# A change to a kernel

A Trainium2 kernel in Tile. Each change is traced through the code before it is run; then its result is given, and at the end why.

## The inputs

From the reference program:

~~~python
D_MODEL = 1024
BATCH = 1
SEQ = 256
DEPTH = 2
N_EVEN = (DEPTH + 1) // 2
N_ODD = DEPTH // 2
DN_ALPHA = (2.0 * DEPTH) ** 0.25
DN_BETA = (8.0 * DEPTH) ** -0.25
LN_EPS = 1e-5
NEG = -1e30
Q_BLOCK = 128
GM_WIDTH = D_MODEL // 2
GM_GROUPS = 4
GM_GROUP_DIM = GM_WIDTH // GM_GROUPS
GM_CHUNK = 128
MLA_HEADS = 8
MLA_NOPE = 64
MLA_ROPE = 32
MLA_V = 64
MLA_Q_RANK = D_MODEL // 4
MLA_KV_RANK = D_MODEL // 8
ROPE_BASE = 10000.0
AB_IN = 2 * GM_WIDTH + MLA_Q_RANK + MLA_KV_RANK + MLA_ROPE
AB_MIX = GM_WIDTH + MLA_HEADS * MLA_V
AB_SPLITS = (GM_WIDTH, 2 * GM_WIDTH, 2 * GM_WIDTH + MLA_Q_RANK,
             2 * GM_WIDTH + MLA_Q_RANK + MLA_KV_RANK)
NSA_HEADS = 16
NSA_GROUPS = 2
NSA_HPG = NSA_HEADS // NSA_GROUPS
NSA_DH = 64
NSA_CMP_LEN = 32
NSA_CMP_STRIDE = 16
NSA_CMP_HIDDEN = 256
NSA_SEL_LEN = 64
NSA_TOPK = 8
NSA_SEL_QBLOCK = 64
NSA_WINDOW = 512
NSA_BRANCHES = 3
NSA_KV = NSA_GROUPS * NSA_DH
C_MIX = NSA_HEADS * NSA_DH
NSA_FORCE = 1e4
MOE_GROUPS = 4
TOP_K = 2
def setup_inputs(seed=0):
    out = dict(first_inputs(seed))
    for name, value in second_inputs(seed + 1).items():
        if name != "x":
            out[name + "_2"] = value
    return out
def setup_inputs(seed=0):
    import zlib
    import numpy as np
    out = dict(_drawn_inputs(seed))
    spreads = {}
    factors = {'ab_gm_ln_b': 3.218,
     'ab_mla_q_norm': 4.335,
     'c_gate_b': 2.726,
     'mlstm_b_i_2': 45.608,
     'mlstm_norm_w_2': 3.019,
     'norm_xattn_w_2': 8.0,
     'norm_mem_w_2': 3.113,
     'norm_final_w_2': 8.411}
    for name, (base, spread) in spreads.items():
        noise = np.random.default_rng([zlib.crc32(name.encode()), seed]).standard_normal(out[name].shape)
        drawn = base * np.exp(spread * noise) if base else spread * noise
        out[name] = __import__('jax').numpy.asarray(drawn.astype(out[name].dtype))
    for name, factor in factors.items():
        out[name] = (out[name] * factor).astype(out[name].dtype)
    return out
~~~

## The kernel

This version passes the check below. Parts that the changes do not touch are left out, as marked.

~~~python
import itertools
import math
from contextlib import ExitStack, contextmanager
import numpy as np
import concourse.bass as bass
import concourse.tile as tile
from concourse import mybir
F32 = mybir.dt.float32
F32R = mybir.dt.float32r
BF = mybir.dt.bfloat16
I32 = mybir.dt.int32
U32 = mybir.dt.uint32
# ... lines 13 to 16 left out
D = 1024
# ... lines 18 to 120 left out
def _prepare(inp):
# ... lines 122 to 160 left out
    def units(gate, up, down):
        n, u = gate.shape[0], gate.shape[2] // 256
# ... lines 163 to 171 left out
    def ff(x):
        return x.reshape((-1,) + x.shape[-2:])
# ... lines 174 to 226 left out
class Builder:
    def __init__(self, tc, ctx, aps, out):
        self.tc, self.nc, self.a, self.out = tc, tc.nc, aps, out
        nc = self.nc
        self.const = ctx.enter_context(tc.tile_pool(name="const", bufs=1))
        self.state = ctx.enter_context(tc.tile_pool(name="state", bufs=1))
        self.ring = ctx.enter_context(tc.tile_pool(name="ring", bufs=RING))
        self.psum = ctx.enter_context(tc.tile_pool(name="ps", bufs=8, space=bass.MemoryType.PSUM))
        self.row = ctx.enter_context(tc.tile_pool(name="row", bufs=3))
        self.tmp = ctx.enter_context(tc.tile_pool(name="tmp", bufs=2))
# ... lines 237 to 243 left out
        first = [("ab_in", 0, k0, ks, 416) for k0, ks in _slots(D, 416)]
        self.early[first[0]] = self.load(*first[0])
        nc.sync.dma_start(self.x[:, 1, :], aps["x"][128:256, :])
        for f in first[1:]:
# ... lines 248 to 250 left out
        self.identb = self.const.tile([128, 128], BF, name="identb")
        nc.vector.tensor_copy(self.identb, self.ident)
        self.identr = self.const.tile([128, 128], F32R, name="identr")
        nc.vector.tensor_copy(self.identr, self.ident)
        self.mnegb = self.const.tile([128, 128], BF, name="mnegb")
        nc.vector.tensor_copy(self.mnegb, self.c("mneg"))
        self.trib = self.const.tile([128, 128], BF, name="trib")
        nc.vector.tensor_tensor(self.trib, self.c("low"), self.ident, op=OP.subtract)
        self.onesb = self.const.tile([128, 128], BF, name="onesb")
# ... lines 260 to 272 left out
    def bank(self, *shape, dt=F32):
        n = 1
        for d in shape:
            n *= d
        t = self.psum.tile([128, 512], F32, name="ps")
        v = t[:, :n]
        if len(shape) == 2:
            v = v.rearrange("p (a b) -> p a b", a=shape[0])
        elif len(shape) == 3:
            v = v.rearrange("p (a b c) -> p a b c", a=shape[0], b=shape[1])
        return v
# ... lines 284 to 290 left out
    def copy(self, dst, src, scale=1.0):
        self.flip ^= 1
        if self.flip:
            return self.nc.scalar.activation(dst, src, AF.Copy, scale=scale)
# ... lines 295 to 297 left out
    def copy_act(self, dst, src):
        return self.nc.scalar.activation(dst, src, AF.Copy)
    def split(self, h, l, src):
        return [self.nc.scalar.activation(h, src, AF.Copy),
                self.nc.vector.tensor_tensor(l, src, h.bitcast(F32), op=OP.subtract)]
    def rsqrt(self, v, shape, name="rs"):
        nc = self.nc
        y = self.tmp.tile([128] + shape, F32, name=name)
        t = self.tmp.tile([128] + shape, F32, name=name + "t")
        nc.vector.tensor_scalar(y.bitcast(I32), v.bitcast(I32), -0.5, 1597463007.0,
                                op0=OP.mult, op1=OP.add)
        for _ in range(3):
# ... lines 310 to 313 left out
    def rsqrt1(self, v, name):
        nc = self.nc
        y = self.tmp.tile([128, 1], F32, name=name)
        t = self.tmp.tile([128, 1], F32, name=name + "t")
# ... lines 318 to 340 left out
    def load_split(self, name, b, ks0=None, after=None):
        K, blocks = DENSE[name]
        nb = blocks[b]
        for k0, ks in _slots(K, nb):
            if ks0 not in (None, k0):
                continue
            w = self.load(name, b, k0, ks, nb)
            for p0 in range(0, ks, 2):
                n = min(2, ks - p0)
                h = self.spl.tile([128, 1024], F32R, name="wh")[:, :n * nb].rearrange(
                    "p (k n) -> p k n", k=n)
                lo = self.spl.tile([128, 1024], F32R, name="wl")[:, :n * nb].rearrange(
                    "p (k n) -> p k n", k=n)
                with self.behind(after and after(k0 + p0)):
                    self.split(h, lo, w[:, p0:p0 + n, :])
                for k in range(n):
                    yield k0 + p0 + k, h[:, k, :], lo[:, k, :]
    def mm3(self, ps, xt, k, t, wh, wl, first, last):
        mm = self.nc.tensor.matmul
        xh, xl = xt
        mm(ps, xh[:, k, t], wh, start=first, stop=False)
        mm(ps, xh[:, k, t], wl, start=False, stop=False)
        mm(ps, xl[:, k, t], wh, start=False, stop=last)
    def dense_a(self, xt, name, b):
        K, blocks = DENSE[name]
        nb, kt = blocks[b], K // 128
        ps = [self.bank(nb) for _ in range(2)]
        for k, wh, wl in self.load_split(name, b):
            for i in range(2):
                self.mm3(ps[i], xt, k, slice(i * 128, (i + 1) * 128), wh, wl, k == 0, k == kt - 1)
        return ps
    def dense_t(self, xt, name, b, ready):
        K, blocks = DENSE[name]
        nb, kt = blocks[b], K // 128
        after = ready(0)
        ws = list(self.load_split(name, b, after=lambda k: after[0] if k < FIRST else after[1]))
        for i in range(2):
            if i:
                ready(i)
            ps = self.bank(nb)
            for k, wh, wl in ws:
                self.mm3(ps, xt, k, slice(i * 128, (i + 1) * 128), wh, wl, k == 0, k == kt - 1)
            yield i, ps
    def dense_b(self, xt, name, b):
        xh, xl = xt
        K, blocks = DENSE[name]
        nb, kt = blocks[b], K // 128
        nch = nb // 128
        ps = [self.bank(2, 256) for _ in range(-(-nch // 2))]
        mm = self.nc.tensor.matmul
        for k, wh, wl in self.load_split(name, b):
            for c in range(nch):
                o = ps[c // 2][:, c % 2, :]
                f = slice(c * 128, (c + 1) * 128)
                mm(o, wh[:, f], xh[:, k, :], start=(k == 0 and c % 2 == 0), stop=False,
                   skip_group_check=True)
                mm(o, wh[:, f], xl[:, k, :], start=False, stop=False, skip_group_check=True)
                mm(o, wl[:, f], xh[:, k, :], start=False, stop=(k == kt - 1), skip_group_check=True)
            yield
        return [ps[c // 2][:, c % 2, :] for c in range(nch)]
    @contextmanager
    def behind(self, ins):
        with ExitStack() as st:
            for i in ins or ():
                st.enter_context(self.tc.issue_after(i.ins))
            yield
    def new_xt(self):
        return (self.state.tile([128, 8, 256], F32R, name="xth"),
                self.state.tile([128, 8, 256], F32R, name="xtl"))
    def transpose_in(self, xt, i, k0, src, copy=None):
        h, lo = xt
        out = []
        t = slice(i * 128, (i + 1) * 128)
        kt = src.shape[1] // 128
        for k in range(0, kt, 4):
            n = min(4, kt - k)
            ps = self.bank(n, 128)
            for a in range(n):
                self.nc.tensor.transpose(ps[:, a, :], src[:, (k + a) * 128:(k + a + 1) * 128], self.ident)
            d = slice(k0 + k, k0 + k + n)
            if lo is None:
                out.append((copy or self.copy)(h[:, d, t], ps))
# ... lines 423 to 428 stand in the diff
        nh = -(-n // 512)
        st = self.tmp.tile([128, 2, 2, 6], F32, name="st")
        mv = self.tmp.tile([128, 2, 2], F32, name="mv")
        v = self.tmp.tile([128, 2], F32, name="var")
        for i in range(2):
            for h in range(nh):
                nc.vector.bn_stats(st[:, i, h, :], r[:, i, h * 512:min(n, (h + 1) * 512)])
            nc.vector.bn_aggr(mv[:, i, :], st[:, i, :nh, :])
        return mv, v
    def stats(self, r, i, b):
        if b == 0 and i == 0:
            self.st = self.tmp.tile([128, 2, 2, 6], F32, name="st")
# ... lines 441 to 457 stand in the diff
            c = slice(h * 512, (h + 1) * 512)
            nc.vector.scalar_tensor_tensor(src[:, i, c], src[:, i, c], mv[:, 0:1], g[:, c],
                                           op0=OP.subtract, op1=OP.mult)
        for h in range(2):
            c = slice(h * 512, (h + 1) * 512)
            last = nc.vector.scalar_tensor_tensor(self.x[:, i, c], src[:, i, c], rs, b[:, c],
                                                  op0=OP.mult, op1=OP.add)
        if i == 1:
            self.pending = None
        return [last]
# ... lines 468 to 474 stand in the diff
        for i in range(2):
            self.ln_tile(i)
    def squares(self, src, i, b, junk):
        if b == 0 and i == 0:
            self.ss = self.tmp.tile([128, 2, 2], F32, name="ss")
        self.nc.scalar.activation(junk, src[:, i, b * 512:(b + 1) * 512], AF.Square,
                                  accum_out=self.ss[:, i, b:b + 1])
    def rms_tile(self, dst, src, i, w):
        nc = self.nc
        v = self.tmp.tile([128, 1], F32, name=f"var{i}")
        nc.vector.tensor_tensor(v, self.ss[:, i, 0:1], self.ss[:, i, 1:2], op=OP.add)
        nc.vector.tensor_scalar(v, v, 2.0 ** 26 / D, 2.0 ** 26 * 1e-6, op0=OP.mult, op1=OP.add)
        rs = self.rsqrt1(v, f"rs{i}")
        for h in range(2):
            c = slice(h * 512, (h + 1) * 512)
            last = nc.vector.scalar_tensor_tensor(dst[:, c], src[:, c], rs, w[:, c], op0=OP.mult,
                                                  op1=OP.mult)
        return last
    def rms_into(self, xt, dst, w):
# ... lines 494 to 500 stand in the diff
            done.append(self.rms_tile(dst[i], self.x[:, i, :], i, w))
            last = self.transpose_in(xt, i, 0, dst[i])
            return first, [last[-1]]
        return ready
    def causal_mask(self, out, n=1):
        rhs = self.mnegb if n == 1 else self.mnegb[:, None, :].to_broadcast([128, n, 128])
        self.nc.tensor.matmul(out, self.identb, rhs, start=False, stop=True, skip_group_check=True)
    def softmax(self, ps, nb, pool, rsum, bufs):
        nc = self.nc
        n = ps.shape[2]
        m = pool.tile([128, 4], F32, name="smax", bufs=4)
        nc.vector.tensor_reduce(m[:, :nb], ps, axis=AX.X, op=OP.max, negate=True)
        p = pool.tile([128, 512], F32, name="sp", bufs=bufs)[:, :nb * n]
        for j in range(nb):
            nc.scalar.activation(p[:, j * n:(j + 1) * n], ps[:, j, :], AF.Exp, bias=m[:, j:j + 1],
                                 accum_out=rsum[:, j:j + 1])
        return p
    def attend(self, jobs, pool, bufs):
        live = []
        for n in range(len(jobs) + 2):
            if n < len(jobs):
                scores, sums, _ = jobs[n]
                live.append([self.softmax(ps, ps.shape[1], pool, r, bufs)
                             for ps, r in zip(scores(), sums)])
                yield
            if 1 <= n <= len(jobs):
                live[n - 1] = [self.p_transposed(p, pool, bufs) for p in live[n - 1]]
                yield
            if n >= 2:
                for b, pt in enumerate(live[n - 2]):
                    jobs[n - 2][2](b, pt)
                yield
    @staticmethod
    def run(gen):
        while True:
            try:
                next(gen)
            except StopIteration as e:
                return e.value
    @staticmethod
    def turns(*gens):
        gens = list(gens)
        while gens:
            for g in list(gens):
                for _ in range(g[1]):
                    try:
                        next(g[0])
                    except StopIteration:
                        gens.remove(g)
                        break
                    yield
    def p_transposed(self, p, pool, bufs):
        m = p.shape[1] // 128
        ps = self.bank(m, 128)
        for j in range(m):
            self.nc.tensor.transpose(ps[:, j, :], p[:, j * 128:(j + 1) * 128], self.ident)
        pt = pool.tile([128, 512], F32, name="pt", bufs=bufs)[:, :m * 128].rearrange(
            "p (a b) -> p a b", a=m)
        self.copy(pt, ps)
        return pt
    def moments(self, norm, i, b, junk):
        if norm == "ln":
            self.stats(self.x, i, b)
        else:
            self.squares(self.x, i, b, junk)
    def residual_part(self, xt, name, k0, scale):
        for b in range(2):
            ps = [self.bank(512) for _ in range(2)]
            n = 0
            for k, wh, wl in self.load_split(name, b, k0):
                for i in range(2):
                    self.mm3(ps[i], xt, k, slice(i * 128, (i + 1) * 128), wh, wl, n == 0, n == 3)
                n += 1
                yield
            for i in range(2):
                x = self.x[:, i, b * 512:(b + 1) * 512]
                self.nc.vector.scalar_tensor_tensor(x, x, scale, ps[i], op0=OP.mult, op1=OP.add)
    def residual_last(self, xt, name, k0, norm, ready):
        ws = [list(self.load_split(name, b, k0)) for b in range(2)]
        for i in range(2):
# ... lines 581 to 589 left out
    def ab_mixer(self):
        nc, tc = self.nc, self.tc
        mm, tr = nc.tensor.matmul, nc.tensor.transpose
        with tc.tile_pool(name="ab", bufs=1) as wk, \
                tc.tile_pool(name="abs", bufs=SPLIT) as self.spl:
# ... lines 595 to 627 left out
            for i, ps in self.dense_t(xt, "ab_in", 0,
                                      lambda i: (self.transpose_in(xt, i, 0, self.x[:, i, :])[:0],) * 2):
                nc.scalar.activation(cc[:, i, :], ps, AF.Copy)
# ... lines 631 to 688 left out
            cb = cos[:, :, None, :].to_broadcast([128, 2, 9, 16])
            sb = sin[:, :, None, :].to_broadcast([128, 2, 9, 16])
# ... lines 691 to 696 left out
            for i in range(2):
                nc.vector.tensor_copy(kk[:, i, :, 64:96],
                                      q[:, i, 8:9, 64:96].to_broadcast([128, 8, 32]))
            mv, var = self.layer_norm(v, None, None)
            nc.vector.tensor_scalar(var, mv[:, :, 1], 1e-5, None, op0=OP.add)
            rs = self.rsqrt(var, [2])
            ws = wk.tile([128, 4, 128], F32, name="ws")
            nc.gpsimd.tensor_tensor(ws, self.s("gm_ws").rearrange("p (g t) -> p g t", g=4),
                                    self.c("low")[:, None, :].to_broadcast([128, 4, 128]), op=OP.mult)
            for i in range(2):
                nc.vector.scalar_tensor_tensor(v[:, i, :], v[:, i, :], mv[:, i, 0:1], gg,
# ... lines 708 to 720 left out
            o = [self.bank(8, 64) for _ in range(2)]
# ... lines 722 to 758 left out
            def ready(i):
                nc.vector.reciprocal(rsum[i], rsum[i])
                nc.vector.tensor_tensor(yb[:, i, :].rearrange("p (h d) -> p h d", h=8), o[i],
                                        rsum[i][:, :, None].to_broadcast([128, 8, 64]), op=OP.mult)
# ... lines 763 to 765 left out
    def nsa_mixer(self):
        nc, tc = self.nc, self.tc
        mm, tr = nc.tensor.matmul, nc.tensor.transpose
        with tc.tile_pool(name="nsa", bufs=1) as wk, \
                tc.tile_pool(name="nsas", bufs=SPLIT) as self.spl:
# ... lines 771 to 773 left out
            def ready(i):
                last = ln(i)
                last = last, self.transpose_in(xt, i, 0, self.x[:, i, :])[-1:]
                return last
# ... lines 778 to 785 left out
            for c in range(2):
# ... lines 787 to 796 left out
                nc.vector.tensor_tensor(
                    b[:, :, :, 0:15], win,
                    self.s("cpos", c * 16, 16)[:, :, None, None].to_broadcast([128, 16, 2, 15]), op=OP.add)
# ... lines 800 to 816 left out
            def compress():
# ... lines 818 to 845 left out
                for g in range(2):
                    ps = self.bank(64)
                    rep = wk.tile([128, 2, 8, 16], F32, name="rep", bufs=2)
                    nc.vector.tensor_copy(rep, hT[:, :, 1, g:g + 1, :].to_broadcast([128, 2, 8, 16]))
# ... lines 850 to 853 left out
                    nc.vector.tensor_tensor(vb, ps[:, None, :].to_broadcast([128, 8, 64]),
                                            self.c("bd")[:, :, None].to_broadcast([128, 8, 64]),
# ... lines 856 to 859 left out
            def compressed(g):
# ... lines 861 to 874 left out
                nc.vector.tensor_tensor(sc, ps, cn[:, :, None, :].to_broadcast([128, 2, 8, 16]), op=OP.add)
                mx = wk.tile([128, 2, 8], F32, name="mx", bufs=2)
                mb = mx[:, :, :, None].to_broadcast([128, 2, 8, 16])
# ... lines 878 to 884 left out
                nc.vector.tensor_tensor(sc, sc, cv[:, :, None, :].to_broadcast([128, 2, 8, 16]), op=OP.mult)
# ... lines 886 to 904 left out
            def job(g, i, h):
                nk = (i + 1) * 128
                m = 2 - i
                def scores():
                    while g not in asked:
                        next(aside)
                    if h == 0:
                        obs[g, i] = [self.bank(8, 64) for _ in range(2)]
                    pss = [self.bank(2 * m, nk) for _ in range(2)]
# ... lines 914 to 935 left out
            def merge(g, i):
# ... lines 937 to 939 left out
                for br in range(2):
# ... lines 941 to 944 left out
                    cb = cf[:, :, None].to_broadcast([128, 8, 64])
# ... lines 946 to 1001 left out
        ps = self.bank(3, n)
# ... lines 1003 to 1012 left out
    def rounds(self, wk, mxc, first):
# ... lines 1014 to 1016 left out
        nc.vector.tensor_scalar(c[:, 0:1], mxc, float(first) + 0.5, None, op0=OP.is_ge)
        nc.vector.tensor_scalar(c[:, 1:2], mxc, float(first) + 128.5, None, op0=OP.is_ge)
# ... lines 1019 to 1021 left out
    def overflow(self, ri, srcs, pm, wgt, acc, n, first, nunits, fetch, norm):
# ... lines 1023 to 1025 left out
        with tc.If(nr > 0):
            with tc.tile_pool(name="ovf", bufs=1) as wk:
                fst = wk.tile([128, 1], F32, name="fst")
                cur = wk.tile([128, 1], F32, name="cur")
                nc.vector.memset(fst, float(first))
                with tc.For_i(0, nr, 1):
                    nc.vector.memset(cur, 0.0)
                    with tc.For_i(0, n, 1) as e:
# ... lines 1034 to 1038 left out
                        eb = eq[:, None, :].to_broadcast([128, 2, n])
# ... lines 1040 to 1067 left out
                        yp = [self.bank(512) for _ in range(2)]
# ... lines 1069 to 1127 left out
    def mem_kv(self, l, pool):
# ... lines 1129 to 1134 left out
        ss = self.tmp.tile([128, 2], F32, name="ss")
        v = self.tmp.tile([128, 2], F32, name="var")
# ... lines 1137 to 1141 left out
        for i in range(2):
            nc.scalar.activation(me[i], me[i], AF.Copy, scale=rs[:, i:i + 1])
        for k in range(0, 8, 2):
            ps = self.bank(2, 256)
            for a in range(2):
# ... lines 1147 to 1149 left out
                nc.scalar.activation(mT[:, k + a, :], ps[:, a, :], AF.Copy,
# ... lines 1151 to 1153 left out
        ps = [self.bank(2, 256) for _ in range(2)]
# ... lines 1155 to 1162 left out
        for c in range(2):
            nc.scalar.activation(kv[:, c * 512:(c + 1) * 512], ps[c].rearrange("p a t -> p (a t)"),
                                 AF.Copy)
# ... lines 1166 to 1168 left out
        for i in range(2):
# ... lines 1170 to 1173 left out
            nc.scalar.activation(kv[:, i * 512:(i + 1) * 512], ps, AF.Copy)
        nc.gpsimd.dma_start(out[:, 1, :], kv)
    @staticmethod
    def pump(gen, n):
        for _ in range(n):
            next(gen, None)
    def moe1(self, l):
# ... lines 1181 to 1183 left out
        with tc.tile_pool(name=f"m1r{l}", bufs=1) as rk:
            with tc.tile_pool(name=f"m1{l}", bufs=1) as wk, \
                    tc.tile_pool(name=f"m1w{l}", bufs=EXTRA) as self.extra:
# ... lines 1187 to 1191 left out
                sel = wk.tile([128, 2, 32], BF, name="sel")
                wgt = rk.tile([128, 2, 32], F32, name="wgt")
                for i in range(2):
                    self.ln_tile(i)
                    xT = wk.tile([128, 8, 128], F32, name="xg", bufs=2)
                    last = self.transpose_in((xT, None), 0, 0, x[:, i, :], self.copy_act)
# ... lines 1198 to 1207 left out
                    nc.vector.tensor_tensor(le.rearrange("p (g e) -> p g e", g=4),
                                            lg[:, i, 8:40].rearrange("p (g e) -> p g e", g=4),
                                            pen[:, :, None].to_broadcast([128, 4, 8]), op=OP.add)
# ... lines 1211 to 1220 left out
                with self.behind(last):
# ... lines 1222 to 1224 left out
                mxc, _ = self.positions(wk, sel, 32, pm)
                def gather(n):
                    G = wk.tile([128, 2, 4, 32], F32R, name="G", bufs=2)
                    for i in range(2):
                        nc.vector.tensor_tensor(
                            G[:, i], self.c("iota", 0, 32)[:, None, :].to_broadcast([128, 4, 32]),
                            pm[:, i, n * 4:(n + 1) * 4, None].to_broadcast([128, 4, 32]),
# ... lines 1232 to 1259 left out
                for n in range(8):
# ... lines 1261 to 1284 left out
                    yp = [self.bank(512) for _ in range(2)]
# ... lines 1286 to 1314 left out
    def hybrid(self, l):
        nc, tc = self.nc, self.tc
        mm, tr = nc.tensor.matmul, nc.tensor.transpose
        with tc.tile_pool(name=f"hy{l}", bufs=1) as wk:
# ... lines 1319 to 1339 left out
            nc.vector.tensor_tensor_scan(F, self.c("ones").to_broadcast([128, 256]), ab, 0.0, op0=OP.mult, op1=OP.add)
# ... lines 1341 to 1351 left out
            nc.scalar.activation(Fh, F, AF.Copy, scale=-1.0)
# ... lines 1353 to 1359 left out
            for c in range(4):
                nc.scalar.activation(pad[:, c, 3:259], ps[c], AF.Copy)
# ... lines 1362 to 1403 left out
            def mlstm():
                for hp in range(2):
                    pm = self.bank(2, 256)
                    for a in range(2):
                        h = 2 * hp + a
                        mm(pm[:, a, :], self.ident[64:68, 64 + h:65 + h].to_broadcast([4, 128]), M, start=True,
                           stop=True)
                    pss = [self.bank(384) for _ in range(2)]
# ... lines 1412 to 1436 left out
                    nc.scalar.activation(hm[:, :, 2 * hp:2 * hp + 2, :], ps, AF.Copy)
                    yield
            def mlstm_norm():
# ... lines 1440 to 1446 left out
                def by_head(t):
                    return t[:, :, :, None].to_broadcast([128, 2, 4, 64])
# ... lines 1449 to 1456 left out
                nc.vector.tensor_tensor(h2f, h2f, mnr[:, None, :].to_broadcast([128, 2, 256]), op=OP.mult)
                nc.vector.tensor_tensor(cat[:, :, 0:256], h2f, so, op=OP.mult)
            def conv_norm():
                ct = wk.tile([128, 2, 256], F32, name="sg")
                for i in range(2):
# ... lines 1462 to 1464 left out
                    nc.scalar.activation(ct[:, i, :], ps, AF.Copy)
                mv, var = self.layer_norm(ct, None, None)
                nc.vector.tensor_scalar(var, mv[:, :, 1], 1e-6, None, op0=OP.add)
                rs = self.rsqrt(var, [2])
                for i in range(2):
                    nc.vector.scalar_tensor_tensor(ct[:, i, :], ct[:, i, :], mv[:, i, 0:1], clw,
# ... lines 1471 to 1475 left out
            def job(i, c):
                nk = (i + 1) * 128
                def scores():
                    if c == 0:
                        obs[i] = self.bank(8, 64)
                    pss = [self.bank(2, nk) for _ in range(2)]
# ... lines 1482 to 1486 left out
                    for a in range(2):
                        for b in range(2):
                            h = 2 * (c + b) + a
                            for f in (Fh, Fl):
                                mm(pss[a][:, b, :], self.identr[:, 64 + h:65 + h].to_broadcast([128, 128]),
# ... lines 1492 to 1494 left out
                def values(a, pt):
# ... lines 1496 to 1500 left out
                    if (c, a) == (2, 1):
                        nc.vector.reciprocal(rsum[i], rsum[i])
                        nc.vector.tensor_tensor(
                            cat[:, i, 512:1024].rearrange("p (c a d) -> p a c d", c=4, a=2),
                            obs[i].rearrange("p (c a) d -> p a c d", a=2),
                            rsum[i][:, :, :, None].to_broadcast([128, 2, 4, 64]), op=OP.mult)
# ... lines 1507 to 1519 left out
    def xattn(self, l):
        nc, tc = self.nc, self.tc
        mm, tr = nc.tensor.matmul, nc.tensor.transpose
        with tc.tile_pool(name=f"xa{l}", bufs=1) as wk:
# ... lines 1524 to 1535 left out
            def job(i, h):
# ... lines 1537 to 1544 left out
                def values(b, pt):
# ... lines 1546 to 1549 left out
                    if h == 2:
                        nc.vector.reciprocal(rsum[i], rsum[i])
                        nc.vector.tensor_tensor(o2[:, i, :].rearrange("p (h d) -> p h d", h=4), obs[i],
                                                rsum[i][:, :, None].to_broadcast([128, 4, 128]),
# ... lines 1554 to 1573 left out
    def swiglu_units(self, units, wk, ready=None):
        nc = self.nc
        mm, tr = nc.tensor.matmul, nc.tensor.transpose
        def down(un, w, hT):
            _, _, _, nt, y, first, last, _, after = un
            ws = self.split_slot(w)
            steps = [(x, i) for x in ws for i in range(nt)]
            if last:
                steps.sort(key=lambda v: v[1])
            for n, ((ch, wh, wl), i) in enumerate(steps):
                c, nn = divmod(ch, 2)
                self.mm3(y()[i][nn], hT, c, slice(i * 128, (i + 1) * 128), wh, wl, first and c == 0,
                         last and c == 1)
                if last and n % 4 == 3:
                    after(i)
        prev = None
        for un in units:
            table, idx, xt, nt, y, first, last, ahead, after = un
# ... lines 1592 to 1594 left out
            gu = [self.bank(512) for _ in range(nt)]
# ... lines 1596 to 1623 left out
    def ffn(self):
        nc, tc = self.nc, self.tc
        with tc.tile_pool(name="ffn", bufs=1) as wk:
            nrm = [wk.tile([128, D], F32, name="nrm", bufs=2) for _ in range(2)]
            xt = self.new_xt()
            y = [[self.bank(512) for _ in range(2)] for _ in range(2)]
# ... lines 1630 to 1637 left out
    def moe2(self):
# ... lines 1639 to 1641 left out
        with tc.tile_pool(name="m2r", bufs=1) as rk:
            with tc.tile_pool(name="m2", bufs=1) as wk:
# ... lines 1644 to 1647 left out
                sel = wk.tile([128, 2, 8], BF, name="sel")
                wgt = rk.tile([128, 2, 8], F32, name="wgt")
                for i in range(2):
                    self.rms_tile(hx[i], x[:, i, :], i, nw)
                    xT = wk.tile([128, 8, 128], F32, name="xgh", bufs=2)
                    last = self.transpose_in((xT, None), 0, 0, hx[i], self.copy_act)
# ... lines 1654 to 1660 left out
                with self.behind(last):
# ... lines 1662 to 1665 left out
                marks = [placed, last[-1]]
                ri = self.rounds(rk, mxc, 128)
                st, yb = {}, {}
                def prep(e):
# ... lines 1670 to 1675 left out
                    for src, dst in zip((xh, xl), xg):
                        for k in range(0, 8, 4):
# ... lines 1678 to 1682 left out
                            nc.scalar.activation(dst[:, k:k + 4, :], ps, AF.Copy)
# ... lines 1684 to 1690 left out
                    nc.scalar.activation(St, ps, AF.Copy)
# ... lines 1692 to 1694 left out
                    ws = wk.tile([128, 1], F32, name="ws", bufs=2)
                    nc.vector.tensor_copy(ws, ps)
                    st[e] += [St, ws]
                def start(e):
                    yb[e] = [[self.bank(512) for _ in range(2)]]
                def finish(e):
                    _, St, ws = st.pop(e)
                    yp, = yb.pop(e)
                    yh = wk.tile([128, D], F32R, name="yh", bufs=1)
                    yl = wk.tile([128, D], F32R, name="yl", bufs=1)
                    for nn in range(2):
                        nf = slice(nn * 512, (nn + 1) * 512)
                        nc.scalar.activation(yh[:, nf], yp[nn], AF.Copy, scale=ws)
                        nc.vector.scalar_tensor_tensor(yl[:, nf], yp[nn], ws, yh[:, nf].bitcast(F32),
                                                       op0=OP.mult, op1=OP.subtract)
                    yield
                    for i in range(2):
                        for nn in range(2):
                            nf = slice(nn * 512, (nn + 1) * 512)
                            ps = self.bank(512)
                            mm(ps, St[:, i * 128:(i + 1) * 128], yh[:, nf], start=True, stop=False)
                            mm(ps, St[:, i * 128:(i + 1) * 128], yl[:, nf], start=False, stop=True)
                            nc.vector.tensor_tensor(x[:, i, nf], x[:, i, nf], ps, op=OP.add)
                            if e == 7:
                                self.moments("rms", i, nn, ps)
                coming, going = [prep(0)], []
                def ahead(e, u):
                    if u == 0:
                        start(e)
                    if u == 1 and coming:
                        self.run(coming.pop())
                    if u == 1 and going:
                        self.run(going.pop())
                    if u == 2 and e < 7:
                        coming.append(prep(e + 1))
                    if u > 3 and coming:
                        next(coming[0], None)
                def after(e):
                    g = finish(e)
                    if e < 7:
                        next(g)
                        going.append(g)
                    else:
                        self.run(g)
                self.pump(coming[0], 5)
                self.swiglu_units(
                    [("wm2", e * 11 + u, (lambda e=e: st[e][0]), 1, (lambda e=e: yb[e]), u == 0, u == 10,
                      (lambda e=e, u=u: ahead(e, u)), (lambda i, e=e: after(e)))
                     for e in range(8) for u in range(11)], wk, lambda i: (marks, marks))
            def fetch(w, e, u):
                for s in range(3):
                    nc.gpsimd.dma_start(w[:, 4 * s:4 * s + 4, :], self.a["wm2"][
                        bass.ds(e * 11 + u, 1), s].rearrange("o p (a f) -> (o p) a f", a=4))
                return lambda c, nn: 2 * c + nn
            self.overflow(ri, [xh.bitcast(F32), xl.bitcast(F32)], pm, wgt, x, 8, 128, 11, fetch, "rms")
    def final(self):
        nc, tc = self.nc, self.tc
        with tc.tile_pool(name="fin", bufs=1) as wk:
            r = wk.tile([128, 2, D], F32, name="r")
            w = self.rows("nfin")
            for i in range(2):
                self.rms_tile(r[:, i, :], self.x[:, i, :], i, w)
                nc.sync.dma_start(self.out[i * 128:(i + 1) * 128, :], r[:, i, :])
    def store_x(self):
        for i in range(2):
            self.nc.sync.dma_start(self.out[i * 128:(i + 1) * 128, :], self.x[:, i, :])
    def phases(self):
        return [lambda: self.ab_mixer(),
                lambda: self.moe1(0),
                lambda: self.nsa_mixer(),
                lambda: self.moe1(1),
                lambda: self.hybrid(0),
                lambda: self.xattn(0),
                lambda: self.ffn(),
                lambda: self.hybrid(1),
                lambda: self.xattn(1),
                lambda: self.moe2(),
                lambda: self.final()]
RING = 8
EXTRA = 7
# ... lines 1775 to 1780 stand in the diff
        b = Builder(tc, ctx, aps, out)
        if first:
            b.nc.sync.dma_start(b.sm, aps["sm"])
        for l in range(2):
            if first > 1 + 2 * l and last > 5 + 3 * l:
                with tc.tile_pool(name=f"pre{l}", bufs=1) as wk:
                    b.run(b.mem_kv(l, wk))
        if first >= 4:
            with tc.tile_pool(name="pre", bufs=1) as wk:
                j = wk.tile([128, 512], F32, name="j")
                for i in range(2):
                    for h in range(2):
                        b.squares(b.x, i, h, j)
        spl = ExitStack()
        for n, f in enumerate(b.phases()[:last]):
            if n == 4:
                b.spl = spl.enter_context(tc.tile_pool(name="spl", bufs=SPLIT))
            if n == 8:
                b.extra = spl.enter_context(tc.tile_pool(name="m2w", bufs=EXTRA2))
            if n >= first:
                f()
            if n == 9:
                spl.close()
        if last < 11:
            b.settle()
            b.store_x()
        spl.close()
def kernel(**inputs):
    import concourse.bacc as bacc
    from concourse.bass_utils import run_bass_kernel_spmd
    arrays = {f"in_{k}": v for k, v in _prepare(inputs).items()}
    nc = bacc.Bacc("TRN2", target_bir_lowering=False, num_devices=1)
    aps = {k[3:]: nc.dram_tensor(k, a.shape, mybir.dt.from_np(a.dtype), kind="ExternalInput").ap()
           for k, a in arrays.items()}
    out = nc.dram_tensor("out_0_dram", (S, D), F32, kind="ExternalOutput").ap()
    with tile.TileContext(nc, schedule_with_timeline_sim=True) as tc:
        build(tc, aps, out)
    r = run_bass_kernel_spmd(nc, [arrays], core_ids=[0])
    return r.results[0]["out_0_dram"].reshape(1, S, D)
~~~

## The check

Each version is built for the chip and then run in the instruction-level simulator with its race detector on. The run must end, and the outputs must be finite and agree with the reference within bounds. A version can fail by a data race, a semaphore race, a deadlock, NaN or inf, wrong values, a read of memory that it has not written, or a refusal by the build. The simulator fills memory that was never written with NaN and refuses most reads of bytes that still belong to an earlier tile. Tile gives a tile its slot at its first write; tiles of one tag take their slots in the order in which the code first writes them, while other ready work may be reordered; a deadlock over slots is found when the kernel is built. The race detector takes semaphore waits and drains, with what follows from them, as order. Queue order serves between TensorE's matmuls and transposes, except in the row-tile case below; on another engine it does not order a compute instruction's write after an earlier compute instruction's read, whatever the distance. It also counts as data races, when nothing orders them, two engines on one PSUM bank and 32-partition quadrant, reads included; two matmuls from different row tiles of one tiling mode into one bank and quadrant; and two Pool instructions in which different Q7 cores both read or both write the same 16 partitions, the cores being counted from each operand's start partition. A wait on an engine's compute instruction covers its earlier compute instructions. Most reads of SBUF or PSUM bytes last written under another tensor's name are refused, padding included.

## Change 1, to the kernel above

~~~diff
--- before.py
+++ after.py
@@ -423,6 +423,12 @@
             else:
                 out += self.split(h[:, d, t], lo[:, d, t], ps)
         return out
+    def warm(self, t, n):
+        ps = self.bank(4, 128)
+        t = t.bitcast(BF)
+        for _ in range(n):
+            self.nc.tensor.matmul(ps[:t.shape[1]], t, self.identb[:, None, :].to_broadcast([128, 4, 128]),
+                                  start=True, stop=True)
     def layer_norm(self, r, g, b):
         nc = self.nc
         n = r.shape[2]
@@ -441,17 +447,19 @@
         self.nc.vector.bn_stats(self.st[:, i, b, :], r[:, i, b * 512:(b + 1) * 512])
     def ln_later(self, src, g, b, eps):
         self.pending = src, g, b, eps
-    def ln_tile(self, i, after=()):
+    def ln_tile(self, i, after=(), warm=0):
         if self.pending is None:
             return []
         with self.behind(after):
-            return self._ln_tile(i)
-    def _ln_tile(self, i):
+            return self._ln_tile(i, warm)
+    def _ln_tile(self, i, warm):
         nc = self.nc
         src, g, b, eps = self.pending
         mv = self.tmp.tile([128, 2], F32, name=f"mv{i}")
         v = self.tmp.tile([128, 1], F32, name=f"var{i}")
         nc.vector.bn_aggr(mv, self.st[:, i])
+        if warm:
+            self.warm(mv, warm)
         nc.vector.tensor_scalar(v, mv[:, 1:2], eps, 2.0 ** 26, op0=OP.add, op1=OP.mult)
         rs = self.rsqrt1(v, f"rs{i}")
         for h in range(2):
@@ -468,7 +476,7 @@
     def ln_tiles(self):
         last = []
         def tile(i):
-            last[:] = self.ln_tile(i, last)
+            last[:] = self.ln_tile(i, last, 0 if i else WARM[0])
             return list(last)
         return tile
     def settle(self):
@@ -494,7 +502,7 @@
         late = self.pending is not None
         done = []
         def ready(i):
-            first = self.ln_tile(i, done) if late else []
+            first = self.ln_tile(i, done, 0 if i else WARM[1]) if late else []
             if late:
                 for b in range(2):
                     self.squares(self.x, i, b, dst[i][:, b * 512:(b + 1) * 512])
@@ -1775,6 +1783,7 @@
 EXTRA2 = 3
 SPLIT = 4
 FIRST = 2
+WARM = [12, 20]
 W = [2, 1, 2, 2, 1, 2, 2, 1, 8, 1, 1, 1, 1]
 def build(tc, aps, out, first=0, last=11):
     with ExitStack() as ctx:
~~~

### Trace

1. The hunks, in order.
 - Hunk 1 adds `warm(t, n)`. It takes one `self.bank(4, 128)` (tag "ps", 8 slots, 2 KiB per partition), a BF view of `t`, and issues `n` matmuls into `ps[:t.shape[1]]`.
 - Hunk 2 gives `ln_tile` and `_ln_tile` a `warm` count. After `bn_aggr` it calls `self.warm(mv, warm)` with `mv` of [128, 2] F32.
 - Hunk 3: `ln_tiles` passes `0 if i else WARM[0]`.
 - Hunk 4: `rms_into` passes `0 if i else WARM[1]`.
 - Hunk 5 sets `WARM = [12, 20]`.

2. Which calls warm? Tile 0 through `ln_tiles` issues 12 matmuls and tile 0 through `rms_into` with `late` issues 20. Tile 1 issues none. The direct `self.ln_tile(i)` calls in `moe1` and `settle` use the default 0. With `pending` None, `ln_tile` returns before `warm`. `nsa_mixer` uses `last = ln(i)`; the line that binds `ln` is left out, though its form fits `ln_tiles`.

3. Shapes. `mv` holds 2 fp32, 8 bytes per partition, so `t.bitcast(BF)` is [128, 4], with each fp32 giving a low and a high half. The stationary operand is K=128, M=4. The moving operand is `identb[:, None, :].to_broadcast([128, 4, 128])`, 512 columns, the same form that `causal_mask` uses. The output is `ps[:4]`, [4, 4, 128] fp32, 2048 bytes, exactly one bank. Both operands are bf16 in SBUF and the output is fp32 in PSUM, which TensorE may write. If the bitcast kept two columns, `t.shape[1]` would follow it, so the output still matches.

4. Are the operands written? `identb` is filled in the constructor by `nc.vector.tensor_copy(self.identb, self.ident)`. `mv` is filled in both columns and all 128 partitions by `nc.vector.bn_aggr(mv, self.st[:, i])` immediately before. The view carries the name of the same tile. Nothing unwritten is read.

5. Is the new read of `mv` ordered? The writer is VectorE and the reader is TensorE, a dependency for which Tile emits a semaphore. Later uses of `mv` in `_ln_tile` are `mv[:, 1:2]` and `mv[:, 0:1]`, both reads. The next tile in that slot of `tmp` waits for a release that depends on every accessor, including these matmuls. No race follows.

6. PSUM. All 12 or 20 matmuls write the same bank from the same full-height row tile, so queue order serves between them. No engine reads `ps`. Each has `start=True`, which clears the bits for the bank in quadrant 0 and overwrites. The bits are left set on 512 columns of quadrant 0. Could a later owner of the bank accumulate on that? Printed groups open with a start: `mm3` with `first`, `dense_b` with `k == 0 and c % 2 == 0`, and each later start clears the bank again over its quadrants. Groups in left-out lines already have to cope with banks left by earlier matmuls.

7. Slots. Does the additional "ps" tile block the build? At tile 0 of `rms_into` inside `ffn`, the four `y` banks are asked for but not yet written, so they hold nothing. In `dense_t`, `ready(0)` runs before `ps = self.bank(nb)`. The warm bank needs only `mv` and `identb`, and is released after its last matmul with no reader. It can therefore be waited on by a later tile without a cycle. A cycle would need eight older live banks that depend on something after this point; the printed lines show none. Callers in left-out regions cannot be checked.

8. Order edges. `with self.behind(after)` at tile 0 has an empty `last` or `done`, so no edge is added. For tile 1 the anchor is the final `scalar_tensor_tensor` of tile 0, on VectorE, and no warm matmul exists there. `_ln_tile` still returns `[last]`.

9. Values. What does the BF view contain? The high half of an fp32 is its truncated bf16: finite for a finite mean or variance. The low half is the bottom 16 mantissa bits read as sign, 8 exponent bits, 7 mantissa bits. Those are arbitrary bits. When bits 14 to 7 of the fp32 mantissa are all ones, the view is inf or NaN, for example 0x3F807FC0, whose low half 0x7FC0 is a bf16 NaN.

10. How often? Roughly 1 in 256 low halves. One call has 128 partitions × 2 values = 256 low halves, so a hit has probability 1 − (255/256)^256, about 63 %. Over several warm calls in the run a hit is nearly sure: with four calls, about 98 %.

11. What happens on a hit? A column of the stationary operand holds inf or NaN at partition p. The product is `t.T @ identb`; every column of row m sums over all 128 partitions, and all but four of the 512 columns include `NaN × 0` or `inf × 0`, both NaN. So a row of `ps`, 512 values, turns NaN, or with an inf weight NaN in all but four values, which turn inf. Does it reach the output? No instruction reads `ps`, and a later `start=True` overwrites rather than adds, so the result `out` stays clean.

12. Does that PSUM value matter? The check counts NaN or inf that appears on the way, not only in the output. A matmul that writes NaN into PSUM is such a value, and it comes from finite, fully written `mv`. The Trainium skill does not say whether a dead NaN is tolerated; on the chip it would be harmless.

13. Weighing. Races, slots, shapes and uninitialised reads close at steps 3 to 8. The one finding is the non-finite bf16 pattern in the low halves of `mv`, met first at an early warm call by data, independent of schedule. If the simulator checks instruction values for finiteness, the run is expected to stop there; if only outputs are looked at, the version would pass, because `ps` is never read. The forecast is NaN or inf on the way, with considerable doubt.

Verdict before the run: it produces NaN or inf (chance of passing: 42 in 100).

### Result

The version produced NaN or inf.

~~~text
NonfiniteError: the PE array's copy of I-5854's weights has 1 nan elements, 0.1953125%
~~~

## Trying a fix

Steps 9 and 10 found this fault. The weights of I-5854 are the BF view of `mv`, 128 × 4 = 512 elements, so 1 nan is the message's 0.1953125%. A repair can keep the two high halves and leave out the two low halves.

~~~diff
--- before.py
+++ after.py
@@ -426,5 +426,5 @@
     def warm(self, t, n):
         ps = self.bank(4, 128)
-        t = t.bitcast(BF)
+        t = t.bitcast(BF)[:, :].rearrange("p (a b) -> p a b", b=2)[:, :, 1]
         for _ in range(n):
             self.nc.tensor.matmul(ps[:t.shape[1]], t, self.identb[:, None, :].to_broadcast([128, 4, 128]),
~~~

The odd BF elements hold sign, exponent and top mantissa bits of mean and variance, so finite `mv` gives finite weights and sums. The stationary operand becomes [128, 2] with a step of 2, and the output `ps[:2]` still fits one bank. No tile, instruction or semaphore dependency is added. The remaining risks are the strided view being refused and a later fault that the first stop hid; both look small. Chance of passing: 88 in 100.

The patched version passed the check.

The run confirms that weights taken from the high halves load as finite and that the strided view is accepted; the patched version was not run on a chip. The patch cures the reported fault, because the low halves are never read; the outputs did not depend on these products before it either. It keeps the warm bank, the counts 12 and 20 and the direct dependency on `mv`, and gives up only two of the four stationary columns. The printed lines show no other bf16 view of fp32 data.

## Why change 1 failed

The rule that decides the case comes from the message: the weights loaded into the PE array for a matmul, as opposed to a transpose, must be finite, whether or not anything reads the product. The bit layout comes from the code. Before the change, no printed line fed `mv` to a matmul; VectorE used its two columns as fp32 values.

On a chip the NaN would stay in a bank that nothing reads. By the Trainium skill's PSUM page a start matmul overwrites what it writes, and the printed groups open with a start. Only the checker objects; the failing version was not run on a chip.

The trace in hindsight. The forecast was right. Step 9 decided it, with step 3 giving the [128, 4] view. Recounted: 0x7FC0 is a bf16 NaN, (255/256)^256 is about 0.37, and four calls give about 98 %. Steps 3 and 9 hold.

Step 10's four calls were an assumption, since the callers are partly left out. Step 12 guessed that a dead NaN counts. The result settles that for weights, where the check trips on the PE array's copy of them rather than on a value in PSUM. Steps 6 and 7 rested partly on left-out lines; the patched version keeps the bank, the start flags and the counts and passes, which settles the doubt of step 6 for the simulator only; that of step 7, over slots, is settled by the build.

To carry over. When a change feeds fp32 data to a matmul through a bf16 bitcast, even for a result nobody reads, check whether the low halves can form inf or NaN patterns, because this checker tests the loaded weights themselves.
